# A change to a kernel

A Trainium2 kernel in Tile for eight cores. Each change is traced through the code before it is run; then its result is given, and at the end why.

## The inputs

From the reference program:

~~~python
D_MODEL = 2048
BATCH = 1
SEQ = 256
DEPTH = 2
HEAD_DIM = 128
N_Q_HEADS = 12
N_KV_HEADS = 4
GROUP = N_Q_HEADS // N_KV_HEADS
N_MEM_HEADS = 4
MEM_LEN = 256
WINDOW = 128
SW_BLOCK = 128
MOBA_BLOCK = 256
MOBA_TOPK = 3
MOBA_Q_CHUNK = 16
D_FF = 4 * D_MODEL
N_A_LAYERS = DEPTH // 2
N_B_LAYERS = DEPTH - N_A_LAYERS
ALPHA = (2 * DEPTH) ** 0.25
BETA = (8 * DEPTH) ** -0.25
LN_EPS = 1e-5
NEG_INF = -1e30
Q_W = N_Q_HEADS * HEAD_DIM
KV_W = N_KV_HEADS * HEAD_DIM
MQ_W = N_MEM_HEADS * HEAD_DIM
MIX_W = Q_W + MQ_W
IN_A_W = Q_W + 2 * KV_W + MQ_W
kernel_name = "yoco_swa_sink_moba_memory_deepnorm"
_drawn_inputs = setup_float32
def setup_float32(seed: int = 0) -> dict:
    key = jax.random.key(0)
    ks = jax.random.split(key, 12)
    nrm = jax.random.normal
    s = D_MODEL ** -0.5
    x = nrm(ks[0], (BATCH, SEQ, D_MODEL), jnp.float32)
    mem = nrm(ks[1], (BATCH, MEM_LEN, D_MODEL), jnp.float32)
    col_a = jnp.concatenate([jnp.ones((Q_W + KV_W,)), jnp.full((KV_W,), BETA),
                             jnp.ones((MQ_W,))]).astype(jnp.float32)
    w_in_a = nrm(ks[2], (N_A_LAYERS, D_MODEL, IN_A_W), jnp.float32) * s * col_a
    sinks_a = nrm(ks[3], (N_A_LAYERS, N_Q_HEADS), jnp.float32) * 0.5
    w_q_b = nrm(ks[4], (N_B_LAYERS, D_MODEL, MIX_W), jnp.float32) * s
    col_kv = jnp.concatenate([jnp.ones((KV_W,)), jnp.full((KV_W,), BETA)]).astype(jnp.float32)
    w_kv_shared = nrm(ks[5], (D_MODEL, 2 * KV_W), jnp.float32) * s * col_kv
    col_m = jnp.concatenate([jnp.ones((MQ_W,)), jnp.full((MQ_W,), BETA)]).astype(jnp.float32)
    w_mem_kv = nrm(ks[6], (DEPTH, D_MODEL, 2 * MQ_W), jnp.float32) * s * col_m
    w_o = nrm(ks[7], (DEPTH, MIX_W, D_MODEL), jnp.float32) * (MIX_W ** -0.5) * BETA
    w_up = nrm(ks[8], (DEPTH, D_MODEL, D_FF), jnp.float32) * s
    w_down = nrm(ks[9], (DEPTH, D_FF, D_MODEL), jnp.float32) * (D_FF ** -0.5) * BETA
    ln_g = 1.0 + 0.02 * nrm(ks[10], (DEPTH, 2, D_MODEL), jnp.float32)
    ln_b = 0.02 * nrm(ks[11], (DEPTH, 2, D_MODEL), jnp.float32)
    return {"x": x, "mem": mem, "w_in_a": w_in_a, "sinks_a": sinks_a, "w_q_b": w_q_b,
            "w_kv_shared": w_kv_shared, "w_mem_kv": w_mem_kv, "w_o": w_o,
            "w_up": w_up, "w_down": w_down, "ln_g": ln_g, "ln_b": ln_b}
def setup_float32(seed=0):
    import zlib
    import numpy as np
    out = dict(_drawn_inputs(seed))
    spreads = {}
    factors = {'mem': 4.319, 'sinks_a': 8.0, 'w_mem_kv': 3.655}
    for name, (base, spread) in spreads.items():
        noise = np.random.default_rng([zlib.crc32(name.encode()), seed]).standard_normal(out[name].shape)
        drawn = base * np.exp(spread * noise) if base else spread * noise
        out[name] = __import__('jax').numpy.asarray(drawn.astype(out[name].dtype))
    for name, factor in factors.items():
        out[name] = (out[name] * factor).astype(out[name].dtype)
    return out
def setup_inputs():
    return {k: jnp.asarray(v).astype(jnp.bfloat16) for k, v in setup_float32(0).items()}
~~~

## The kernel

This version passes the check below.

~~~python
import numpy as np
import ml_dtypes
import concourse.bass as bass
from concourse import mybir
BF = mybir.dt.bfloat16
F32 = mybir.dt.float32
ALU = mybir.AluOpType
ACTF = mybir.ActivationFunctionType
ALPHA = 4.0 ** 0.25
EPS = 1e-5
SCALE = 128.0 ** -0.5
GROUPS = [list(range(8))]
DEPTH_Q = 3
KORD = list(range(0, 16, 2)) + list(range(1, 16, 2))
def input_shard_spec():
    c = ("core_a", "core_b", "hbm")
    return {
        "mem": (None, None, c),
        "w_up": (None, None, c),
        "w_down": (None, c, None),
    }
def _tables():
    slopes = (2.0 ** (-8.0 * np.arange(1, 13) / 12.0)).astype(np.float32)
    per = np.zeros((8, 128, 6), np.float32)
    sel = np.zeros((8, 13, 2), np.float32)
    for r in range(8):
        p, par = r // 2, r % 2
        ha = 3 * p + 2 * par
        pair = [slopes[ha], np.float32(0.0) if par else slopes[3 * p + 1]]
        for i in range(2):
            hi = pair[i].astype(ml_dtypes.bfloat16).astype(np.float32)
            per[r, :, 2 * i] = -hi
            per[r, :, 2 * i + 1] = -(pair[i] - hi)
        per[r, :, 4] = 1.0 - par
        per[r, :, 5] = par
        sel[r, ha, 0] = -1.0
        sel[r, 12 if par else 3 * p + 1, 1] = -1.0
    q = np.arange(128)[:, None]
    k = np.arange(128)[None, :]
    neg = -1e33
    cur = np.where(q >= k, -(q - k), neg).astype(np.float32)
    prev_w = np.where(k > q, -(q + 128 - k), neg).astype(np.float32)
    prev_c = (-(q + 128 - k)).astype(np.float32)
    d0 = np.concatenate([cur, np.full((128, 128), neg)], 1)
    dw = np.concatenate([prev_w, cur], 1)
    dc = np.concatenate([prev_c, cur], 1)
    ident = np.eye(128)
    gsel = np.zeros((128, 128))
    gsel[np.arange(128) // 16, np.arange(128)] = 1.0
    cb = np.concatenate([ident, gsel, d0, dw, dc], 1).astype(ml_dtypes.bfloat16)
    tok = np.arange(128) % 16
    bm = (tok[:, None] == tok[None, :]).astype(np.float32) / 2048.0
    return per, sel.astype(ml_dtypes.bfloat16), cb, bm
def kernel(tc, ins, outs):
    nc = tc.nc
    V, S, T, SP, G = nc.vector, nc.scalar, nc.tensor, nc.sync, nc.gpsimd
    per_np, sel_np, cb_np, bm_np = _tables()
    per_d = nc.inline_tensor(per_np, name="tab_per")
    sel_d = nc.inline_tensor(sel_np, name="tab_sel")
    cb_d = nc.inline_tensor(cb_np, name="tab_cb")
    bm_d = nc.inline_tensor(bm_np, name="tab_bm")
    pid = SP.partition_id()
    par = pid % 2
    pr = pid // 2
    prs = {"T": None, "S": None, "V": None}
    for e, eng in (("T", T), ("S", S), ("V", V)):
        prs[e] = eng.snap(eng.partition_id() // 2).with_bounds(min_val=0, max_val=3)
    ha = SP.snap(pid + pr + par).with_bounds(min_val=0, max_val=11)
    x = ins["x"]
    with (
        tc.sbuf_pool(name="w", bufs=1) as wp,
        tc.sbuf_pool(name="act", bufs=1) as ap,
        tc.sbuf_pool(name="wk", bufs=2) as wk,
        tc.psum_pool(name="ps", bufs=1) as ps,
    ):
        paced = []
        def dma(out, in_, cost=1):
            ins_ = SP.dma_start(out=out, in_=in_)
            paced.append(ins_)
            if len(paced) > DEPTH_Q:
                tc.add_manual_dep(
                    ins_.ins,
                    paced[-1 - DEPTH_Q].ins.name,
                    mybir.DependencyInfo(mybir.DependencyClass.Sync, mybir.DependencyReason.DATA),
                    reason="bound the queue ahead of exchanges",
                )
            return ins_
        def load(shape, dt, src, name, pool=ap):
            t = pool.tile(shape, dt, name=name)
            SP.dma_start(out=t[:], in_=src)
            return t
        memn = ap.tile([128, 2, 256], BF, name="memn")
        ident_t = ap.tile([128, 128], BF, name="ident")
        ident = ident_t[:]
        xn = [wk.tile([128, 2048], BF, name="y") for b in range(2)]
        def load_x(eng, b):
            for c in range(2):
                eng.dma_start(
                    out=xn[b][:, 1024 * c : 1024 * c + 1024],
                    in_=x[0, 128 * b : 128 * b + 128, 1024 * c : 1024 * c + 1024],
                )
        S.dma_start(out=ident, in_=cb_d[:, 0:128])
        S.dma_start(out=memn[:], in_=ins["mem"][0].rearrange("(h t) c -> t h c", t=128))
        load_x(S, 0)
        S.preload_act_table_set("natural_log_exp_and_others")
        def load_cols(tile_ap, src2d, off):
            for k in range(2):
                dma(
                    tile_ap[:, 8 * k : 8 * k + 8, :],
                    src2d[1024 * k : 1024 * k + 1024, bass.ds(off, 128)].rearrange("(k j) c -> j k c", j=128),
                )
        WA = ins["w_in_a"][0]
        QB = ins["w_q_b"][0]
        KVB = ins["w_kv_shared"]
        offb_a = SP.snap(128 * (3 * pr + 1) + par * (2560 - 128 - 256 * pr)).with_bounds(min_val=128, max_val=2944)
        offb_b = SP.snap(128 * (3 * pr + 1) + par * (1536 - 128 - 256 * pr)).with_bounds(min_val=128, max_val=1920)
        kvo = SP.snap(128 * pr + 512 * par).with_bounds(min_val=0, max_val=896)
        mo = SP.snap(128 * pr + 512 - 512 * par).with_bounds(min_val=0, max_val=896)
        wq, wkv, wm, wo = [], [], [], []
        wup, wdn = [], []
        def load_qkv(l):
            q_ = [wp.tile([128, 16, 128], BF, name=f"wq{l}{i}", tag=f"wq{i}") for i in range(2)]
            kv_ = wp.tile([128, 16, 128], BF, name=f"wkv{l}", tag="wkv")
            qs, ob = (WA, offb_a) if l == 0 else (QB, offb_b)
            load_cols(kv_, WA if l == 0 else KVB, kvo + 1536 if l == 0 else kvo)
            load_cols(q_[0], qs, 128 * ha)
            load_cols(q_[1], qs, ob)
            wq.append(q_)
            wkv.append(kv_)
        def load_mem(l):
            m_ = wp.tile([128, 16, 128], BF, name=f"wm{l}", tag="wm")
            load_cols(m_, ins["w_mem_kv"][l], mo)
            wm.append(m_)
        def load_wo(l):
            o_ = [wp.tile([128, 2048], BF, name=f"wo{l}{i}", tag=f"wo{i}") for i in range(2)]
            for i, off in enumerate((128 * ha, offb_b)):
                for c in range(2):
                    cs = slice(1024 * c, 1024 * c + 1024)
                    dma(o_[i][:, cs], ins["w_o"][l][bass.ds(off, 128), cs])
            wo.append(o_)
        def load_up(l):
            u_ = []
            for c in range(4):
                halves = []
                for hf in range(2):
                    t = wp.tile([128, 8, 256], BF, name=f"wu{l}{c}{hf}", tag=f"wu{c}{hf}")
                    for k in range(2):
                        r0 = 1024 * hf + 512 * k
                        dma(
                            t[:, 4 * k : 4 * k + 4, :],
                            ins["w_up"][l, r0 : r0 + 512, 256 * c : 256 * c + 256].rearrange("(k j) c -> j k c", j=128),
                        )
                    halves.append(t)
                u_.append(halves)
            wup.append(u_)
        def load_down(l):
            d_ = []
            for n in range(4):
                halves = []
                for hf in range(2):
                    t = wp.tile([128, 4, 512], BF, name=f"wd{l}{n}{hf}", tag=f"wd{n}{hf}")
                    for k in range(2):
                        r0 = 512 * hf + 256 * k
                        dma(
                            t[:, 2 * k : 2 * k + 2, :],
                            ins["w_down"][l, r0 : r0 + 256, 512 * n : 512 * n + 512].rearrange(
                                "(k j) c -> j k c", j=128
                            ),
                        )
                    halves.append(t)
                d_.append(halves)
            wdn.append(d_)
        load_mem(0)
        load_x(SP, 1)
        load_qkv(0)
        per = load([128, 6], F32, per_d[bass.ds(pid, 1), :, :].rearrange("o p c -> (o p) c"), "per")
        sel = load([13, 2], BF, sel_d[bass.ds(pid, 1), :, :].rearrange("o p c -> (o p) c"), "sel")
        sk = ap.tile([13, 1], BF, name="sk")
        G.memset(sk[:], -1e30)
        SP.dma_start(out=sk[0:12, :], in_=ins["sinks_a"].rearrange("o h -> h o"))
        cb = load([128, 896], BF, cb_d[:, 128:1024], "cb")
        gsel = cb[:, 0:128]
        dtab = [cb[:, 128 + 256 * i : 384 + 256 * i] for i in range(3)]
        load_wo(0)
        xtok = x[0].rearrange("t (f n) -> t f n", n=256)
        hown = [
            load([128, 256], BF, xtok[bass.ds(16 * pid + 128 * b, 16), :, :].rearrange("t f n -> f t n"), f"hx{b}")
            for b in range(2)
        ]
        bm = load([128, 128], F32, bm_d[:, :], "bm")
        gb_in = ap.tile([8, 4, 2, 256], BF, name="gb_in")
        SP.dma_start(out=gb_in[:, :, 0, :], in_=ins["ln_g"].rearrange("l i (f n) -> f (l i) n", n=256))
        SP.dma_start(out=gb_in[:, :, 1, :], in_=ins["ln_b"].rearrange("l i (f n) -> f (l i) n", n=256))
        load_up(0)
        load_down(0)
        load_mem(1)
        load_qkv(1)
        load_wo(1)
        load_up(1)
        load_down(1)
        def bank(tag, n, shape, dt=F32):
            return ps.tile(shape, dt, tag=tag, name=tag, bufs=n)
        ev, od = per[:, 4:5], per[:, 5:6]
        recv = [[ap.tile([128, 8, 256], BF, name=f"recv{i}{b}")[:] for b in range(2)] for i in range(2)]
        gath1 = ap.tile([128, 2, 2048], BF, name="gath1")
        gath0 = ap.tile([128, 2, 2048], BF, name="gath0")
        gath = [[g_[:, b, :] for b in range(2)] for g_ in (gath0, gath1)]
        xt = gath1[:].rearrange("p b (k t) -> p (b k) t", t=256)
        memt = ap.tile([128, 8, 2, 256], BF, name="memt")
        memt_f = memt[:].rearrange("p r c t -> p r (c t)")
        rmv = ap.tile([128, 8, 256], BF, name="rmv")
        rkv = [ap.tile([128, 8, 128], BF, name=f"rkv{b}") for b in range(2)]
        bufs = recv[0] + recv[1] + [gath0[:], gath1[:], memt[:], rmv[:], rkv[0][:], rkv[1][:]]
        with tc.collective(replica_groups=GROUPS, shared_outs=bufs, sems=30) as cc:
            sems = list(cc.sems)
            def gather(dst, src, how="R p e -> S p R e", sizes=None):
                s = sems.pop(0)
                inc = cc.remote_dma_broadcast_einops(dst, src, remote_sem=s, repeat=how, sizes=sizes)
                cc.wait_inc(s, inc, acquire=[dst])
            def scatter_chunk(dst, y, n, s):
                return cc.remote_dma_broadcast_einops(
                    dst[32 * n : 32 * n + 32],
                    y[:, 512 * n : 512 * n + 512],
                    remote_sem=s,
                    rearrange="R (S t) (f n) -> S (f t) R n",
                    sizes=dict(t=16, f=2),
                )
            ev_t = {}
            clock = [0.0]
            def sig(name, delay=0.0):
                ev_t[name] = clock[0] + delay
            def run(streams):
                live = [[g, 0.0, None, 0] for g in streams]
                while live:
                    best = None
                    for n, st in enumerate(live):
                        at = st[1]
                        if st[2] is not None:
                            if st[2] not in ev_t:
                                continue
                            at = max(at, ev_t[st[2]])
                        key = (max(at, clock[0]), st[3], n)
                        if best is None or key < best[0]:
                            best = (key, st)
                    (at, _, _), st = best
                    clock[0] = at
                    try:
                        cost, delay, wait, low = next(st[0])
                    except StopIteration:
                        live.remove(st)
                        continue
                    clock[0] += cost
                    st[1:] = [clock[0] + delay, wait, low]
            locked, locked_a = [False], [False]
            def take():
                while locked[0]:
                    yield go(0, 0.1)
                locked[0] = True
            def go(cost=0.0, delay=0.0, wait=None, low=0):
                return cost, delay, wait, low
            slo = ap.tile([128, 2, 2, 128], BF, name="slo")
            def slopes_in():
                for i in range(2):
                    for j in range(2):
                        V.tensor_scalar(slo[:, i, j, :], ident, per[:, 2 * i + j : 2 * i + j + 1], None, ALU.mult)
            def gains_in():
                for i in range(4):
                    pg = bank("m", 2, [128, 512])
                    T.matmul(
                        pg[:], lhsT=gsel[0:8, :], rhs=gb_in[:, i].rearrange("p a n -> p (a n)"), start=True, stop=True
                    )
                    S.copy(gb[:, i].rearrange("p a n -> p (a n)"), pg[:])
            gb = ap.tile([128, 4, 2, 256], BF, name="gb")
            mt = ap.tile([128, 2, 256], BF, name="mt")
            ktb = [ap.tile([128, 2, 128], F32, name=f"ktb{l}") for l in range(2)]
            vb = [ap.tile([128, 2, 128], BF, name=f"vb{l}") for l in range(2)]
            kta = [ap.tile([128, 2, 128], BF, name=f"kta{l}") for l in range(2)]
            va = [ap.tile([128, 2, 128], BF, name=f"va{l}") for l in range(2)]
            for l in range(2):
                G.memset(kta[l][:, 1, :], 0.0)
                G.memset(va[l][:, 1, :], 0.0)
            def x_transpose(b, q):
                pt = bank("acc", 2, [128, 4, 128], BF)
                for i in range(4):
                    kb = 4 * q + i
                    T.transpose(pt[:, i, :], xn[b][:, 128 * kb : 128 * kb + 128], ident)
                dst = xt[:, 4 * q : 4 * q + 4, 128 * b : 128 * b + 128]
                if q % 2:
                    S.copy(dst, pt[:])
                else:
                    V.tensor_copy(dst, pt[:])
            def mem_transpose():
                for c in range(2):
                    pt = bank("m", 2, [128, 2, 128], BF)
                    for h in range(2):
                        T.transpose(pt[:, h, :], memn[:, h, 128 * c : 128 * c + 128], ident)
                    S.copy(mt[:, c, :], pt[:].rearrange("p h t -> p (h t)"))
                gather(memt_f, mt[:].rearrange("p c t -> p (c t)"))
            def ht_view(ap_):
                v = ap_.rearrange("p (c r f t) -> p c f r t", c=2, f=8, r=8)
                return lambda kb: v[:, kb % 2, kb // 2]
            def pick(eng, t, i):
                return t[:, bass.ds(2 * prs[eng] + i, 1), :].rearrange("p o t -> p (o t)")
            def mem_kv(l):
                pk = bank("m", 2, [128, 512])
                for kb in KORD:
                    T.matmul(
                        pk[:, 0:256],
                        lhsT=wm[l][:, kb, :],
                        rhs=memt[:, kb // 2, kb % 2, :],
                        start=kb == KORD[0],
                        stop=kb == KORD[-1],
                    )
                    if kb in (6, 14, 7, 15):
                        yield go(0.5)
                mk = wk.tile([128, 256], BF, name="mk", bufs=1)
                S.copy(mk[:], pk[:, 0:256])
                gather(rmv[:], mk[:])
                V.tensor_scalar(ktb[l][:].rearrange("p h t -> p (h t)"), pk[:, 0:256], od, None, ALU.mult)
            def mem_v(l):
                pv = bank("m", 2, [128, 2, 128], BF)
                for h in range(2):
                    T.transpose(pv[:, h, :], pick("T", rmv, 0)[:, 128 * h : 128 * h + 128], ident)
                V.tensor_scalar(vb[l][:], pv[:], od, None, ALU.mult)
                sig(f"mem{l}", 0.5)
            def kv_proj(l, ht, n):
                pk = bank("m", 2, [128, 512])
                for kb in KORD:
                    T.matmul(pk[:, 0:n], lhsT=wkv[l][:, kb, :], rhs=ht(kb), start=kb == KORD[0], stop=kb == KORD[-1])
                kv = wk.tile([128, 256], BF, name="kv", bufs=1)
                S.copy(kv[:, 0:n], pk[:, 0:n])
                return kv
            def q_proj(l, ht, n, i):
                pq = bank("up", 2, [128, 512])
                for kb in KORD:
                    T.matmul(pq[:, 0:n], lhsT=wq[l][i][:, kb, :], rhs=ht(kb), start=kb == KORD[0], stop=kb == KORD[-1])
                q = wk.tile([128, 256], F32 if i else BF, name=f"q{i}")
                S.activation(q[:, 0:n], pq[:, 0:n], ACTF.Copy, scale=-SCALE)
                return q
            def kv_in(l, b):
                pv = bank("m", 2, [128, 128], BF)
                T.transpose(pv[:], pick("T", rkv[b], 1), ident)
                S.copy(kta[l][:, b, :], pick("S", rkv[b], 0))
                V.scalar_tensor_tensor(ktb[l][:, b, :], pick("V", rkv[b], 0), ev, ktb[l][:, b, :], ALU.mult, ALU.add)
                S.copy(va[l][:, b, :], pv[:])
                V.scalar_tensor_tensor(vb[l][:, b, :], pv[:], ev, vb[l][:, b, :], ALU.mult, ALU.add)
            def bias(l, b):
                tab = dtab[0] if b == 0 else dtab[1 + l]
                pls = []
                for i in range(2):
                    pl = bank("lg", 2, [128, 512])
                    for j in range(2):
                        T.matmul(pl[:, 0:256], lhsT=slo[:, i, j, :], rhs=tab, start=j == 0, stop=False)
                    if l == 0:
                        T.matmul(
                            pl[:, 256:257],
                            lhsT=sk[:].to_broadcast([13, 128]),
                            rhs=sel[:, i : i + 1],
                            start=False,
                            stop=False,
                        )
                    pls.append(pl)
                return pls
            def attn(l, b, qt, q0, pls):
                n = 257 if l == 0 else 256
                while locked_a[0]:
                    yield go(0, 0.1)
                locked_a[0] = True
                if pls is None:
                    pls = bias(l, b)
                kt, vv = (kta[l], ktb[l]), (va[l], vb[l])
                nm = wk.tile([128, 2], F32, name="nm")
                den = wk.tile([128, 2], F32, name="den")
                pe = wk.tile([128, 2, 257], F32, name="pe")
                pn = wk.tile([128, 2, 256], BF, name="pn")
                for i in range(2):
                    T.matmul(
                        pls[i][:, 0:256],
                        lhsT=qt[i][:, q0 : q0 + 128],
                        rhs=kt[i][:].rearrange("p h t -> p (h t)"),
                        start=False,
                        stop=True,
                    )
                for i in range(2):
                    V.tensor_reduce(nm[:, i : i + 1], pls[i][:, 0:n], axis=mybir.AxisListType.X, op=ALU.min)
                    S.activation(
                        pe[:, i, 0:n],
                        pls[i][:, 0:n],
                        ACTF.Exp,
                        bias=nm[:, i : i + 1],
                        scale=-1.0,
                        accum_out=den[:, i : i + 1],
                    )
                for i in range(2):
                    V.reciprocal(den[:, i : i + 1], den[:, i : i + 1])
                    V.tensor_scalar(pn[:, i, :], pe[:, i, 0:256], den[:, i : i + 1], None, ALU.mult)
                yield go(1.1 if l == 0 else 0.7, 2.9)
                locked_a[0] = False
                pt = bank("m", 2, [128, 4, 128], BF)
                pts = wk.tile([128, 4, 128], BF, name="pts")
                for i in range(2):
                    for h in range(2):
                        T.transpose(pt[:, 2 * i + h, :], pn[:, i, 128 * h : 128 * h + 128], ident)
                    if i:
                        V.tensor_copy(pts[:, 2:4, :], pt[:, 2:4, :])
                    else:
                        S.copy(pts[:, 0:2, :], pt[:, 0:2, :])
                yield go(0.4, 0.7)
                at = wk.tile([128, 2, 128], BF, name="at")
                po = bank("m", 2, [128, 2, 128])
                for i in range(2):
                    for h in range(2):
                        T.matmul(po[:, i, :], lhsT=vv[i][:, h, :], rhs=pts[:, 2 * i + h, :], start=h == 0, stop=h == 1)
                S.copy(at[:], po[:])
                yield go(0.4, 0.7)
                return at
            def rows_out(s, b, mm, cost, low):
                y = wk.tile([128, 2048], BF, name="y")
                rv = recv[s % 2][b]
                sem = sems.pop(0)
                inc = 0
                for n in range(4):
                    yp = bank("acc", 2, [128, 512])
                    mm(n, yp)
                    dst = y[:, 512 * n : 512 * n + 512]
                    S.copy(dst, yp[:])
                    inc += scatter_chunk(rv, y, n, sem)
                    yield go(cost, 0, None, low)
                cc.wait_inc(sem, inc, acquire=[rv])
                sig(f"y{s}{b}")
            def out_proj(l, b, at):
                def mm(n, yp):
                    for i in range(2):
                        T.matmul(
                            yp[:],
                            lhsT=at[:, i, :],
                            rhs=wo[l][i][:, 512 * n : 512 * n + 512],
                            start=i == 0,
                            stop=i == 1,
                        )
                yield from rows_out(2 * l, b, mm, 0.6 if l else 0.95, 0)
            def up(l, ht):
                ut = wk.tile([128, 8, 128], BF, name="ut")
                for g in range(2):
                    pu = bank("up", 2, [128, 4, 128])
                    for i in range(4):
                        m = 4 * g + i
                        for kb in KORD:
                            T.matmul(
                                pu[:, i, :],
                                lhsT=wup[l][m // 2][kb // 8][:, kb % 8, 128 * (m % 2) : 128 * (m % 2) + 128],
                                rhs=ht(kb),
                                start=kb == KORD[0],
                                stop=kb == KORD[-1],
                            )
                        if i < 3:
                            yield go(1.05, 0, None, 1)
                    r = wk.tile([128, 4, 128], F32, name="r")
                    for c in range(2):
                        S.activation(r[:, 2 * c : 2 * c + 2], pu[:, 2 * c : 2 * c + 2], ACTF.Relu)
                    for c in range(2):
                        S.activation(ut[:, 4 * g + 2 * c : 4 * g + 2 * c + 2, :], r[:, 2 * c : 2 * c + 2], ACTF.Square)
                    yield go(1.05, 0, None, 1)
                return ut
            def down(l, b, ut):
                def mm(n, yp):
                    for k in range(8):
                        T.matmul(
                            yp[:],
                            lhsT=ut[:, k, :],
                            rhs=wdn[l][n][k // 4][:, k % 4, :],
                            start=k == 0,
                            stop=k == 7,
                        )
                yield from rows_out(2 * l + 1, b, mm, 2.1, 1)
            def norm(s, b):
                rv = recv[s % 2][b]
                yield go(0, 2.3)
                yield from take()
                t1 = wk.tile([128, 4, 256], BF, name="t1")
                V.tensor_tensor(t1[:], rv[:, 0:4, :], rv[:, 4:8, :], ALU.add)
                t2 = wk.tile([128, 2, 256], BF, name="t2")
                V.tensor_tensor(t2[:], t1[:, 0:2, :], t1[:, 2:4, :], ALU.add)
                t3 = wk.tile([128, 256], F32, name="t3")
                V.tensor_tensor(t3[:], t2[:, 0, :], t2[:, 1, :], ALU.add)
                z = wk.tile([128, 256], F32, name="z")
                st = wk.tile([128, 2], F32, name="st")
                V.scalar_tensor_tensor(z[:], hown[b][:], ALPHA, t3[:], ALU.mult, ALU.add, accum_out=st[:, 0:1])
                sq = wk.tile([128, 256], F32, name="sq")
                V.scalar_tensor_tensor(sq[:], z[:], 1.0, z[:], ALU.mult, ALU.mult, accum_out=st[:, 1:2])
                yield go(0, 2.7)
                pst = bank("m", 2, [128, 512])
                T.matmul(pst[:, 0:2], lhsT=bm[:], rhs=st[:], start=True, stop=True)
                mv = wk.tile([128, 2], F32, name="mv")
                mean = wk.tile([128, 2], F32, name="mean")
                V.tensor_copy(mean[:], pst[:, 0:2])
                V.scalar_tensor_tensor(mv[:, 0:1], mean[:, 0:1], mean[:, 0:1], mean[:, 1:2], ALU.mult, ALU.subtract)
                V.tensor_scalar(mv[:, 0:1], mv[:, 0:1], 0.0, EPS, ALU.min, ALU.subtract)
                S.activation(mv[:, 1:2], mv[:, 0:1], ACTF.Ln, scale=-1.0)
                S.activation(mv[:, 1:2], mv[:, 1:2], ACTF.Exp, scale=-0.5)
                zg = wk.tile([128, 256], F32, name="zg")
                V.scalar_tensor_tensor(zg[:], z[:], mean[:, 0:1], gb[:, s, 0, :], ALU.subtract, ALU.mult)
                h = ap.tile([128, 256], BF, name=f"h{s}{b}", tag=f"h{b}")
                V.scalar_tensor_tensor(h[:], zg[:], mv[:, 1:2], gb[:, s, 1, :], ALU.mult, ALU.add)
                gt = gath[s % 2][b]
                if s == 3:
                    locked[0] = False
                    gv = gt.rearrange("p (r n) -> p r n", r=8)
                    gather(gv, h[:], "R (f t) e -> S (t f) R e", dict(f=8, t=16))
                    yield go(0, 2.0)
                    o_ = outs[0][0, 128 * b : 128 * b + 128, :].rearrange("(r t) (f n) -> (t f) r n", r=8, f=8)
                    for c in range(2):
                        (SP if c else S).dma_start(out=o_[:, 4 * c : 4 * c + 4], in_=gv[:, 4 * c : 4 * c + 4])
                    return None
                yield go(0, 2.3)
                hs = wk.tile([128, 2, 128], BF, name="hs")
                gc = gt.rearrange("p (c r n) -> p c r n", c=2, r=8)
                for c in range(2):
                    pt = bank("m", 2, [128, 128], BF)
                    T.transpose(pt[:], h[:, 128 * c : 128 * c + 128], ident)
                    V.tensor_copy(hs[:, c, :], pt[:])
                    gather(gc[:, c], hs[:, c, :])
                locked[0] = False
                hf = ap.tile([128, 256], F32, name=f"hf{s}{b}", tag=f"hf{b}")
                V.scalar_tensor_tensor(hf[:], zg[:], mv[:, 1:2], gb[:, s, 1, :], ALU.mult, ALU.add)
                hown[b] = hf
                sig(f"h{s}{b}", 2.6)
                yield go(0.1, 2.6)
                return ht_view(gt)
            qt0, pls0 = [], []
            def start():
                yield go(0, 3.0)
                mem_transpose()
                for b in range(2):
                    for q in range(4):
                        x_transpose(b, q)
                yield go(10.0, 0)
                yield from mem_kv(0)
                sig("mv0", 1.5)
                xr = lambda kb: xt[:, kb, :]
                kv = kv_proj(0, xr, 256)
                for b in range(2):
                    gather(rkv[b][:], kv[:, 128 * b : 128 * b + 128])
                yield go(4.0)
                slopes_in()
                qt0.append(q_proj(0, xr, 256, 0))
                yield go(4.0)
                mem_v(0)
                qt0.append(q_proj(0, xr, 256, 1))
                pls0.append(bias(0, 0))
                yield go(3.0)
                for b in range(2):
                    kv_in(0, b)
                    sig(f"q{b}", 1.0)
                    yield go(0.2)
                yield go(0, 0, "y00")
                gains_in()
                yield go(1.0)
            def later_mem():
                yield go(0, 0, "y10")
                yield from mem_kv(1)
                yield go(0, 3.0)
                mem_v(1)
            def block(b):
                yield go(0, 0, f"q{b}")
                pls = pls0[0] if b == 0 else None
                at = yield from attn(0, b, qt0, 128 * b, pls)
                yield from out_proj(0, b, at)
                ht = yield from norm(0, b)
                ut = yield from up(0, ht)
                yield go(0, 1.0, None, 1)
                yield from down(0, b, ut)
                ht = yield from norm(1, b)
                kv = kv_proj(1, ht, 128)
                gather(rkv[b][:], kv[:, 0:128])
                yield go(1.0)
                qt = []
                for i in range(2):
                    qt.append(q_proj(1, ht, 128, i))
                    yield go(1.0)
                pls = None
                yield go(0.0, 0.6, "mem1")
                kv_in(1, b)
                yield go(0.1, 0.7)
                at = yield from attn(1, b, qt, 0, pls)
                yield from out_proj(1, b, at)
                ht = yield from norm(2, b)
                ut = yield from up(1, ht)
                yield go(0, 1.0, None, 1)
                yield from down(1, b, ut)
                yield from norm(3, b)
            E = mybir.EngineType
            with tc.manual_schedule(engines={E.PE, E.Pool, E.DVE}):
                run([start(), block(0), block(1), later_mem()])
~~~

## The check

Each version is built for the chip and then run in the instruction-level simulator with its race detector on. The run must end, and the outputs must be finite and agree with the reference within bounds. A version can fail by a data race, a semaphore race, a deadlock, NaN or inf, wrong values, a read of memory that it has not written, or a refusal by the build. The simulator fills memory that was never written with NaN and refuses most reads of bytes that still belong to an earlier tile. Tile gives a tile its slot at its first write; tiles of one tag take their slots in the order in which the code first writes them, while other ready work may be reordered; a deadlock over slots is found when the kernel is built.

## Change 1, to the kernel above

~~~diff
--- before.py
+++ after.py
@@ -16,6 +16,7 @@
     c = ("core_a", "core_b", "hbm")
     return {
         "mem": (None, None, c),
+        "w_mem_kv": (None, None, ("hbm", "core_a", "core_b")),
         "w_up": (None, None, c),
         "w_down": (None, c, None),
     }
@@ -25,16 +26,16 @@
     sel = np.zeros((8, 13, 2), np.float32)
     for r in range(8):
         p, par = r // 2, r % 2
-        ha = 3 * p + 2 * par
-        pair = [slopes[ha], np.float32(0.0) if par else slopes[3 * p + 1]]
+        ha = 3 * p + par
+        pair = [slopes[ha], slopes[3 * p + 2] if par else np.float32(0.0)]
         for i in range(2):
             hi = pair[i].astype(ml_dtypes.bfloat16).astype(np.float32)
             per[r, :, 2 * i] = -hi
             per[r, :, 2 * i + 1] = -(pair[i] - hi)
-        per[r, :, 4] = 1.0 - par
-        per[r, :, 5] = par
+        per[r, :, 4] = par
+        per[r, :, 5] = 1.0 - par
         sel[r, ha, 0] = -1.0
-        sel[r, 12 if par else 3 * p + 1, 1] = -1.0
+        sel[r, 3 * p + 2 if par else 12, 1] = -1.0
     q = np.arange(128)[:, None]
     k = np.arange(128)[None, :]
     neg = -1e33
@@ -65,7 +66,7 @@
     prs = {"T": None, "S": None, "V": None}
     for e, eng in (("T", T), ("S", S), ("V", V)):
         prs[e] = eng.snap(eng.partition_id() // 2).with_bounds(min_val=0, max_val=3)
-    ha = SP.snap(pid + pr + par).with_bounds(min_val=0, max_val=11)
+    ha = SP.snap(3 * pr + par).with_bounds(min_val=0, max_val=11)
     x = ins["x"]
     with (
         tc.sbuf_pool(name="w", bufs=1) as wp,
@@ -89,7 +90,7 @@
             t = pool.tile(shape, dt, name=name)
             SP.dma_start(out=t[:], in_=src)
             return t
-        memn = ap.tile([128, 2, 256], BF, name="memn")
+        memn = ap.tile([128, 2, 256], BF, name="memn", tag="hx_m")
         ident_t = ap.tile([128, 128], BF, name="ident")
         ident = ident_t[:]
         xn = [wk.tile([128, 2048], BF, name="y") for b in range(2)]
@@ -102,6 +103,7 @@
         S.dma_start(out=ident, in_=cb_d[:, 0:128])
         S.dma_start(out=memn[:], in_=ins["mem"][0].rearrange("(h t) c -> t h c", t=128))
         load_x(S, 0)
+        load_x(S, 1)
         S.preload_act_table_set("natural_log_exp_and_others")
         def load_cols(tile_ap, src2d, off):
             for k in range(2):
@@ -112,24 +114,29 @@
         WA = ins["w_in_a"][0]
         QB = ins["w_q_b"][0]
         KVB = ins["w_kv_shared"]
-        offb_a = SP.snap(128 * (3 * pr + 1) + par * (2560 - 128 - 256 * pr)).with_bounds(min_val=128, max_val=2944)
-        offb_b = SP.snap(128 * (3 * pr + 1) + par * (1536 - 128 - 256 * pr)).with_bounds(min_val=128, max_val=1920)
+        offb_a = SP.snap(2560 + 128 * pr - par * (2304 - 256 * pr)).with_bounds(min_val=256, max_val=2944)
+        offb_b = SP.snap(1536 + 128 * pr - par * (1280 - 256 * pr)).with_bounds(min_val=256, max_val=1920)
         kvo = SP.snap(128 * pr + 512 * par).with_bounds(min_val=0, max_val=896)
-        mo = SP.snap(128 * pr + 512 - 512 * par).with_bounds(min_val=0, max_val=896)
         wq, wkv, wm, wo = [], [], [], []
         wup, wdn = [], []
-        def load_qkv(l):
-            q_ = [wp.tile([128, 16, 128], BF, name=f"wq{l}{i}", tag=f"wq{i}") for i in range(2)]
+        def load_kv(l):
             kv_ = wp.tile([128, 16, 128], BF, name=f"wkv{l}", tag="wkv")
+            load_cols(kv_, WA if l == 0 else KVB, kvo + 1536 if l == 0 else kvo)
+            wkv.append(kv_)
+        def load_q(l, i):
+            q_ = wp.tile([128, 16, 128], BF, name=f"wq{l}{i}", tag=f"wq{i}")
             qs, ob = (WA, offb_a) if l == 0 else (QB, offb_b)
-            load_cols(kv_, WA if l == 0 else KVB, kvo + 1536 if l == 0 else kvo)
-            load_cols(q_[0], qs, 128 * ha)
-            load_cols(q_[1], qs, ob)
-            wq.append(q_)
-            wkv.append(kv_)
+            load_cols(q_, qs, ob if i else 128 * ha)
+            if i == 0:
+                wq.append([])
+            wq[l].append(q_)
         def load_mem(l):
-            m_ = wp.tile([128, 16, 128], BF, name=f"wm{l}", tag="wm")
-            load_cols(m_, ins["w_mem_kv"][l], mo)
+            m_ = wp.tile([128, 16, 128], BF, name=f"wm{l}")
+            for k in range(2):
+                dma(
+                    m_[:, 8 * k : 8 * k + 8, :],
+                    ins["w_mem_kv"][l].rearrange("(j k) c -> j k c", k=16)[:, 8 * k : 8 * k + 8, :],
+                )
             wm.append(m_)
         def load_wo(l):
             o_ = [wp.tile([128, 2048], BF, name=f"wo{l}{i}", tag=f"wo{i}") for i in range(2)]
@@ -170,9 +177,9 @@
                     halves.append(t)
                 d_.append(halves)
             wdn.append(d_)
+        load_kv(0)
         load_mem(0)
-        load_x(SP, 1)
-        load_qkv(0)
+        load_q(0, 0)
         per = load([128, 6], F32, per_d[bass.ds(pid, 1), :, :].rearrange("o p c -> (o p) c"), "per")
         sel = load([13, 2], BF, sel_d[bass.ds(pid, 1), :, :].rearrange("o p c -> (o p) c"), "sel")
         sk = ap.tile([13, 1], BF, name="sk")
@@ -181,20 +188,24 @@
         cb = load([128, 896], BF, cb_d[:, 128:1024], "cb")
         gsel = cb[:, 0:128]
         dtab = [cb[:, 128 + 256 * i : 384 + 256 * i] for i in range(3)]
+        load_q(0, 1)
         load_wo(0)
+        load_mem(1)
         xtok = x[0].rearrange("t (f n) -> t f n", n=256)
         hown = [
             load([128, 256], BF, xtok[bass.ds(16 * pid + 128 * b, 16), :, :].rearrange("t f n -> f t n"), f"hx{b}")
             for b in range(2)
         ]
         bm = load([128, 128], F32, bm_d[:, :], "bm")
-        gb_in = ap.tile([8, 4, 2, 256], BF, name="gb_in")
+        gb_t = wp.tile([128, 4, 512], BF, name="gb_in", tag="wd31")
+        gb_in = gb_t[0:8].rearrange("f i (a n) -> f i a n", a=2)
         SP.dma_start(out=gb_in[:, :, 0, :], in_=ins["ln_g"].rearrange("l i (f n) -> f (l i) n", n=256))
         SP.dma_start(out=gb_in[:, :, 1, :], in_=ins["ln_b"].rearrange("l i (f n) -> f (l i) n", n=256))
         load_up(0)
         load_down(0)
-        load_mem(1)
-        load_qkv(1)
+        load_kv(1)
+        load_q(1, 0)
+        load_q(1, 1)
         load_wo(1)
         load_up(1)
         load_down(1)
@@ -206,11 +217,12 @@
         gath0 = ap.tile([128, 2, 2048], BF, name="gath0")
         gath = [[g_[:, b, :] for b in range(2)] for g_ in (gath0, gath1)]
         xt = gath1[:].rearrange("p b (k t) -> p (b k) t", t=256)
-        memt = ap.tile([128, 8, 2, 256], BF, name="memt")
-        memt_f = memt[:].rearrange("p r c t -> p r (c t)")
-        rmv = ap.tile([128, 8, 256], BF, name="rmv")
+        memt = ap.tile([128, 16, 256], BF, name="memt")
+        rmv = [ap.tile([128, 8, 256], BF, name=f"rmv{l}") for l in range(2)]
+        warm = ap.tile([128, 512], BF, name="warm")
+        G.memset(warm[:], 0.0)
         rkv = [ap.tile([128, 8, 128], BF, name=f"rkv{b}") for b in range(2)]
-        bufs = recv[0] + recv[1] + [gath0[:], gath1[:], memt[:], rmv[:], rkv[0][:], rkv[1][:]]
+        bufs = recv[0] + recv[1] + [gath0[:], gath1[:], memt[:], rmv[0][:], rmv[1][:], rkv[0][:], rkv[1][:]]
         with tc.collective(replica_groups=GROUPS, shared_outs=bufs, sems=30) as cc:
             sems = list(cc.sems)
             def gather(dst, src, how="R p e -> S p R e", sizes=None):
@@ -229,6 +241,10 @@
             clock = [0.0]
             def sig(name, delay=0.0):
                 ev_t[name] = clock[0] + delay
+            def keep_warm(gap):
+                bk = bank("acc", 2, [128, 512])
+                for _ in range(int(gap / 0.28)):
+                    T.matmul(bk[:], lhsT=warm[:, 0:128], rhs=warm[:], start=True, stop=True)
             def run(streams):
                 live = [[g, 0.0, None, 0] for g in streams]
                 while live:
@@ -243,6 +259,8 @@
                         if best is None or key < best[0]:
                             best = (key, st)
                     (at, _, _), st = best
+                    if at - clock[0] > 0.6:
+                        keep_warm(at - clock[0] - 0.4)
                     clock[0] = at
                     try:
                         cost, delay, wait, low = next(st[0])
@@ -267,7 +285,7 @@
                 for i in range(4):
                     pg = bank("m", 2, [128, 512])
                     T.matmul(
-                        pg[:], lhsT=gsel[0:8, :], rhs=gb_in[:, i].rearrange("p a n -> p (a n)"), start=True, stop=True
+                        pg[:], lhsT=gsel[0:8, :], rhs=gb_t[0:8, i, :], start=True, stop=True
                     )
                     S.copy(gb[:, i].rearrange("p a n -> p (a n)"), pg[:])
             gb = ap.tile([128, 4, 2, 256], BF, name="gb")
@@ -290,12 +308,13 @@
                 else:
                     V.tensor_copy(dst, pt[:])
             def mem_transpose():
+                dst = memt[:].rearrange("p (kk c) t -> p kk c t", c=2)
                 for c in range(2):
                     pt = bank("m", 2, [128, 2, 128], BF)
                     for h in range(2):
-                        T.transpose(pt[:, h, :], memn[:, h, 128 * c : 128 * c + 128], ident)
+                        T.transpose(pt[:, h, :], memn[:, h, c::2], ident)
                     S.copy(mt[:, c, :], pt[:].rearrange("p h t -> p (h t)"))
-                gather(memt_f, mt[:].rearrange("p c t -> p (c t)"))
+                    gather(dst[:, :, c, :], mt[:, c, :], "R (jj kk) t -> S (R jj) kk t", dict(jj=16, kk=8))
             def ht_view(ap_):
                 v = ap_.rearrange("p (c r f t) -> p c f r t", c=2, f=8, r=8)
                 return lambda kb: v[:, kb % 2, kb // 2]
@@ -307,7 +326,7 @@
                     T.matmul(
                         pk[:, 0:256],
                         lhsT=wm[l][:, kb, :],
-                        rhs=memt[:, kb // 2, kb % 2, :],
+                        rhs=memt[:, kb, :],
                         start=kb == KORD[0],
                         stop=kb == KORD[-1],
                     )
@@ -315,12 +334,12 @@
                         yield go(0.5)
                 mk = wk.tile([128, 256], BF, name="mk", bufs=1)
                 S.copy(mk[:], pk[:, 0:256])
-                gather(rmv[:], mk[:])
+                gather(rmv[l][:], mk[:])
                 V.tensor_scalar(ktb[l][:].rearrange("p h t -> p (h t)"), pk[:, 0:256], od, None, ALU.mult)
             def mem_v(l):
                 pv = bank("m", 2, [128, 2, 128], BF)
                 for h in range(2):
-                    T.transpose(pv[:, h, :], pick("T", rmv, 0)[:, 128 * h : 128 * h + 128], ident)
+                    T.transpose(pv[:, h, :], pick("T", rmv[l], 1)[:, 128 * h : 128 * h + 128], ident)
                 V.tensor_scalar(vb[l][:], pv[:], od, None, ALU.mult)
                 sig(f"mem{l}", 0.5)
             def kv_proj(l, ht, n):
@@ -331,7 +350,7 @@
                 S.copy(kv[:, 0:n], pk[:, 0:n])
                 return kv
             def q_proj(l, ht, n, i):
-                pq = bank("up", 2, [128, 512])
+                pq = bank("up" if l else "acc", 2, [128, 512])
                 for kb in KORD:
                     T.matmul(pq[:, 0:n], lhsT=wq[l][i][:, kb, :], rhs=ht(kb), start=kb == KORD[0], stop=kb == KORD[-1])
                 q = wk.tile([128, 256], F32 if i else BF, name=f"q{i}")
@@ -348,7 +367,7 @@
                 tab = dtab[0] if b == 0 else dtab[1 + l]
                 pls = []
                 for i in range(2):
-                    pl = bank("lg", 2, [128, 512])
+                    pl = bank("up" if l == 0 and b else "lg", 2, [128, 512])
                     for j in range(2):
                         T.matmul(pl[:, 0:256], lhsT=slo[:, i, j, :], rhs=tab, start=j == 0, stop=False)
                     if l == 0:
@@ -363,10 +382,10 @@
                 return pls
             def attn(l, b, qt, q0, pls):
                 n = 257 if l == 0 else 256
-                while locked_a[0]:
-                    yield go(0, 0.1)
-                locked_a[0] = True
-                if pls is None:
+                if l:
+                    while locked_a[0]:
+                        yield go(0, 0.1)
+                    locked_a[0] = True
                     pls = bias(l, b)
                 kt, vv = (kta[l], ktb[l]), (va[l], vb[l])
                 nm = wk.tile([128, 2], F32, name="nm")
@@ -395,7 +414,8 @@
                     V.reciprocal(den[:, i : i + 1], den[:, i : i + 1])
                     V.tensor_scalar(pn[:, i, :], pe[:, i, 0:256], den[:, i : i + 1], None, ALU.mult)
                 yield go(1.1 if l == 0 else 0.7, 2.9)
-                locked_a[0] = False
+                if l:
+                    locked_a[0] = False
                 pt = bank("m", 2, [128, 4, 128], BF)
                 pts = wk.tile([128, 4, 128], BF, name="pts")
                 for i in range(2):
@@ -486,7 +506,7 @@
                 z = wk.tile([128, 256], F32, name="z")
                 st = wk.tile([128, 2], F32, name="st")
                 V.scalar_tensor_tensor(z[:], hown[b][:], ALPHA, t3[:], ALU.mult, ALU.add, accum_out=st[:, 0:1])
-                sq = wk.tile([128, 256], F32, name="sq")
+                sq = wk.tile([128, 256], F32, name="sq", bufs=1)
                 V.scalar_tensor_tensor(sq[:], z[:], 1.0, z[:], ALU.mult, ALU.mult, accum_out=st[:, 1:2])
                 yield go(0, 2.7)
                 pst = bank("m", 2, [128, 512])
@@ -529,41 +549,44 @@
                 return ht_view(gt)
             qt0, pls0 = [], []
             def start():
-                yield go(0, 3.0)
+                yield go(0, 2.6)
                 mem_transpose()
+                yield go(0.5)
                 for b in range(2):
                     for q in range(4):
                         x_transpose(b, q)
-                yield go(10.0, 0)
-                yield from mem_kv(0)
-                sig("mv0", 1.5)
+                    yield go(1.2, 1.0)
                 xr = lambda kb: xt[:, kb, :]
+                yield go(0, 2.0)
                 kv = kv_proj(0, xr, 256)
                 for b in range(2):
                     gather(rkv[b][:], kv[:, 128 * b : 128 * b + 128])
-                yield go(4.0)
+                yield go(2.4, 2.0)
+                yield from mem_kv(0)
+                yield go(0, 2.0)
+                qt0.append(q_proj(0, xr, 256, 0))
                 slopes_in()
-                qt0.append(q_proj(0, xr, 256, 0))
-                yield go(4.0)
+                yield go(2.2)
                 mem_v(0)
+                for b in range(2):
+                    pls0.append(bias(0, b))
+                    kv_in(0, b)
+                    yield go(0.9)
                 qt0.append(q_proj(0, xr, 256, 1))
-                pls0.append(bias(0, 0))
-                yield go(3.0)
+                yield go(2.2, 0.5)
                 for b in range(2):
-                    kv_in(0, b)
-                    sig(f"q{b}", 1.0)
-                    yield go(0.2)
+                    sig(f"q{b}", 0.0)
                 yield go(0, 0, "y00")
                 gains_in()
                 yield go(1.0)
             def later_mem():
-                yield go(0, 0, "y10")
+                yield go(0, 0.2, "y00")
                 yield from mem_kv(1)
                 yield go(0, 3.0)
                 mem_v(1)
             def block(b):
                 yield go(0, 0, f"q{b}")
-                pls = pls0[0] if b == 0 else None
+                pls = pls0[b]
                 at = yield from attn(0, b, qt0, 128 * b, pls)
                 yield from out_proj(0, b, at)
                 ht = yield from norm(0, b)
~~~

### Trace

1. The hunks in order.
   - `input_shard_spec` gains `w_mem_kv`, sharded on its last axis.
   - `_tables`: new head assignment, with columns 4 and 5 of `per` swapped and new `sel` rows.
   - `ha`, `offb_a` and `offb_b` are new, and `mo` goes.
   - `memn` gets a tag, and `load_x(S, 1)` moves to the ACT queue.
   - `load_qkv` splits into `load_kv` and `load_q`. `load_mem` uses per-layer tiles and a `(j k)` row split, and the load order changes.
   - `gb_in` becomes a view of `gb_t` on tag `wd31`.
   - `memt` becomes `[128,16,256]`, `rmv` two tiles, `warm` and `keep_warm` are new.
   - `mem_transpose` makes two gathers; `mem_kv` and `mem_v` re-index.
   - `q_proj(0)` uses "acc", `bias(0,1)` uses "up", and the layer-0 attention lock goes.
   - `sq` gets `bufs=1`. `start` is reordered and `later_mem` waits for `y00`.

2. Heads. For pid 0 (p=0, par=0): `ha`=0, `offb_a`=2560 (Q 1536 + KV 1024, the first memory column), `offb_b`=1536. For pid 3 (p=1, par=1): `ha`=4, `offb_a`=2560+128-(2304-256)=640=128·5, `offb_b`=1536+128-1024=640. For pid 7: `ha`=10, second head 2560+384-1536=1408=128·11. The pairs are {3p, memory p} and {3p+1, 3p+2}, so 12+4 heads are each covered once. The table has slope 3p+2 on odd ranks and 0 on even ones, and `sel` uses row 12 (sink -1e30) for the memory head. `od`=1-par now marks memory ranks and `ev`=par marks self ranks. These agree, and all bounds hold.

3. Does the memory weight shard land on the right core? `mem` with (core_a, core_b, hbm) is consumed in rank order R, so rank = 4·core_a + 2·core_b + hbm. With hbm first, the shard index is 4·par + p. Rank 0 gets columns 0..127 (K head 0), rank 1 columns 512..639 (V head 0), rank 7 columns 896..1023 (V head 3). `ktb` is masked by `od` on even ranks, which hold K. `mem_v` picks `2*p + 1`, the odd rank, which sends V. Consistent.

4. Channel order. `m_` puts row 16j+k at partition j, slot k. `memn[:, h, c::2]` makes partition j of `mt` channel 256R+2j+c. With j=8jj+kk this is 16(16R+jj)+2kk+c, so it needs partition 16R+jj and slot 2kk+c. The gather writes `S (R jj) kk t` into the `(kk c)` view at that place. For R=0, j=0, c=0: partition 0, slot 0. For R=3, j=70, c=1: channel 909 = 16·56+13, and jj=8, kk=6 gives partition 56, slot 13. For R=7, j=127, c=1: partition 127, slot 15. All 128×16 rows are written by eight sources. The source slice for c=1 covers 1,3..255, 128 columns.

5. Is that exchange legal? The Trainium skill says an SBUF-side DMA pattern must not step partitions in a later dim. The source order (jj kk) is a single run of 128 partitions. The destination has 16 partitions at an offset set by R, then kk, then t within the row. No later dim steps a partition. The helper's own lowering is not printed.

6. Semaphores. Two memory gathers, two `rmv`, four `rkv`, eight `rows_out`, twelve transposed gathers in norms 0..2 (3·2·2), two in norm 3: 30. The context has `sems=30`, so the last pop finds one.

7. SBUF in bytes, since it grew. Weights: wq 8192, wkv 4096, wm 8192, wo 8192, wu 32768, wd 32768 = 94208. `ap`: memn 1024, ident 256, cb 1792, hx 1024, bm 512, recv 16384, gath 16384, memt 8192, rmv 8192, warm 1024, rkv 4096, slo 1024, gb 4096, mt 1024, ktb 2048, kta/va/vb 3072, h 1024, hf 2048, small tiles about 96: 73312. `wk`: y 8192, mk and kv 1024, q 3072, pe about 4160, pn and pts 4096, at 1024, ut and r 8192, t1 4096, t2, t3, z and zg 8192, sq 1024, hs 1024, small tiles about 320: 44416. Total about 211936, against about 208 KiB. It fits by about 1 KiB.

8. Can tag `wd31` deadlock? `gb_t` is written first, and the layer-0 tile `wd031` waits for the four reads in `gains_in`. Those run on PE after `y00`. What does PE need before then? wkv, wm0, wq and wo0, all loaded earlier than `load_down(0)`. `later_mem`, now also near `y00`, needs wm1, but `load_mem(1)` moved in front of `load_up(0)` and has its own tile. No PE work before `gains_in` needs a weight queued behind `wd031`, so the slot comes free. Its eight partitions are exactly those read by `gb_t[0:8, i, :]`. `gains_in` is emitted first at `y00` (stream 0, equal time), before `norm(0,0)` reads `gb` about five units later.

9. PSUM tags: acc, m, up, lg, two banks each, still eight. `bias(0,0)` holds both lg banks and `bias(0,1)` both up banks. Does layer-0 `up` want those before they are freed? Both blocks wake on `q0` and `q1` at the same time and emit their softmax before any out-projection, so the up banks are released well before `up(0)`. `q_proj(0)` on acc is read by its activation straight away; x transposes are likewise copied out. `pe`, `pn`, `nm` and `den` have two buffers, enough for two unlocked attentions.

10. `keep_warm` writes an acc bank with start and stop true from `warm`, which a Pool memset fills. No one reads the result, and the next acc tile starts with its own `start`. With a gap near 0.2 the loop runs zero times and the tile has no accessor; such a tile never asks for a slot. The "m" bank held by `mem_kv(1)` over its yields leaves one bank, and every "m" user that runs between those yields completes its copy without a yield, so that bank circulates.

11. Order of accumulations into `ktb` and `vb`: `mem_kv(0)` writes `ktb`, `mem_v(0)` writes `vb`, then `kv_in(0,b)` adds. For layer 1, `kv_in` still waits for `mem1`. Would an early layer-1 gather overwrite `rmv` on a slow peer still in `mem_v(0)`? `rmv[1]` is a separate buffer, so no. `memt` is written once. `xt` in `gath1` is last read by `q_proj(0,·,1)` and first rewritten in norm 1, after full exchanges.

12. No step found a failure. The riskiest new access is the gather into `dst[:, :, c, :]`, closed by its `(R jj) kk` map matching `"(j k) c -> j k c"`. The tight limits are 30 semaphores of 30 and about 1 KiB of SBUF, where a refusal would show first. The forecast is that the version passes.

Verdict before the run: it passes the check (chance of passing: 77 in 100).

### Result

The version passed the check.

## Why change 1 passed

A near version deadlocked:

~~~text
concourse.bass_interp.DeadlockException: Deadlock detected!
Tile wd031_209 (needed by I-210, InstDMACopy from kernel.py::79) is waiting for a slot of tag 'wd31' of pool 'w' (bufs=1); all of that tag's slots are held by gb_in_161.
Tile up_500 (needed by I-501, InstMatmult from kernel.py::355) is waiting for a slot of tag 'up' (without tag= or offset=, a tile's tag is its name) of pool 'ps' (bufs=2); all of that tag's slots are held by up_486, up_490.
If the tiles on a line above must be live at the same time, raise bufs= for their tag or give some of them another tag.
[cut]
~~~

From that version to this one:

~~~diff
--- before.py
+++ after.py
@@ -351,5 +351,5 @@
                 return kv
             def q_proj(l, ht, n, i):
-                pq = bank("up", 2, [128, 512])
+                pq = bank("up" if l else "acc", 2, [128, 512])
                 for kb in KORD:
                     T.matmul(pq[:, 0:n], lhsT=wq[l][i][:, kb, :], rhs=ht(kb), start=kb == KORD[0], stop=kb == KORD[-1])
~~~

The riskiest place is the second layer-0 query projection. In `start`, `pls0.append(bias(0, b))` runs for both blocks before `qt0.append(q_proj(0, xr, 256, 1))`. With `bank("up" if l == 0 and b else "lg", 2, [128, 512])`, block 1's two bias tiles take both "up" banks. They stay open until `attn` adds the query-key product and reads the logits. Both products stand behind this very projection in PE's manual order, and the second also needs its result, `qt[1]`.

`pq = bank("up" if l else "acc", 2, [128, 512])` keeps it out of that circle. The earlier "acc" tiles have all been emitted with their copies or need none, so a bank comes free.

The near version differs only in that line, with "up" for both layers. Its message has `up_500`, a matmul's tile, waiting while `up_486` and `up_490` hold the tag. Line 355 is the projection's matmul by the numbering of the hunk above, and the holders are block 1's two biases, the only "up" tiles still open there. The `wd31` line is likely a consequence: `gb_in_161` is released by the matmuls of `gains_in`, which stand behind the stuck one in PE's manual order.

The rule, from the message and the code: a tile cannot take a slot whose holders are released only after it is used. In the kernel before the change, `bias` used only "lg", and block 1's ran inside `attn`, after both projections.

The trace in hindsight. The forecast was right. Step 9 decided it, but only in part: it notes that both biases hold all of "lg" and "up" and that `q_proj(0)` sits on "acc". It then tests the "up" banks against layer-0 `up`, not against the projection that follows the biases in `start`, where the near version locked.

The recounts agree: 30 semaphores of 30, and 211936 bytes against about 212,800, which leaves about 900.

Step 5 rested on the unprinted lowering of the einops helper, and step 3 inferred the rank order from how `mem` is used. The pass settles both for the simulator, along with the slot of `wd31` in step 8; the chip was not run.

To carry over. When a change opens PSUM tiles earlier and leaves them open, check in emission order that nothing needed to close them asks for a bank of the same tag while they hold all of its banks, as `q_proj` would have after both `bias` calls.
